# A change to a kernel

A Trainium2 kernel in raw Bass. Each change is traced through the code before it is run; then its result is given, and at the end why.

## The inputs

From the reference program:

~~~python
D_MODEL = 1024
BATCH = 1
SEQ = 256
DEPTH = 2
DEC_BATCH = 8
DEC_SEQ = 4
PAST_LEN = 1024
PAGE_SIZE = 128
HEAD_DIM = 64
A_HEADS = 6
A_BRANCHES = ((128, 1), (512, 4), (2048, 16))
A_MAX_WINDOW = 2048
B_HEADS = 10
B_KV_HEADS = 2
B_BLOCK = 256
B_TOPK = 3
Q_CHUNK = 128
C_WIDTH = 512
C_GROUP = 16
C_GROUPS = C_WIDTH // C_GROUP
C_STATE = 64
D_HEADS = 8
D_Q_LORA = 256
D_KV_LORA = 128
D_NOPE = 64
D_ROPE = 32
D_VDIM = 64
ROPE_THETA = 10000.0
P_HEADS = 8
P_NKEYS = 128
P_EXPERTS = P_NKEYS * P_NKEYS
P_DKEY = 256
P_TOPK = 16
P_CHUNK = 256
EPS = 1e-6
N_EVEN = (DEPTH + 1) // 2
N_ODD = DEPTH // 2
EVEN_IN = 3 * A_HEADS * HEAD_DIM + B_HEADS * HEAD_DIM + 2 * B_KV_HEADS * HEAD_DIM
EVEN_OUT = (A_HEADS + B_HEADS) * HEAD_DIM
ODD_IN = C_WIDTH + D_Q_LORA + D_KV_LORA + D_ROPE
ODD_OUT = C_WIDTH + D_HEADS * D_VDIM
kernel_name = 'hybrid_dilated_moba_s5_mla_peer_step'
F32 = jnp.float32
~~~

The reference program's inputs, by name, type and shape:

~~~text
x_prompt: float32 [1, 256, 1024]
x_sample: float32 [8, 4, 1024]
cache_a_k: float32 [1, 8, 1024, 6, 64]
cache_a_v: float32 [1, 8, 1024, 6, 64]
cache_b_k: float32 [1, 80, 128, 2, 64]
cache_b_v: float32 [1, 80, 128, 2, 64]
state_c_re: float32 [1, 8, 32, 64]
state_c_im: float32 [1, 8, 32, 64]
cache_d_ckv: float32 [1, 80, 128, 128]
cache_d_kpe: float32 [1, 80, 128, 32]
page_table: int32 [8, 8]
g_mix: float32 [2, 1024]
g_ffn: float32 [2, 1024]
ev_w_in: float32 [1, 1024, 2048]
ev_w_out: float32 [1, 1024, 1024]
ev_g_qa: float32 [1, 64]
ev_g_ka: float32 [1, 64]
ev_g_qb: float32 [1, 64]
ev_g_kb: float32 [1, 64]
od_w_in: float32 [1, 1024, 928]
od_w_out: float32 [1, 1024, 1024]
s5_a_re: float32 [1, 32, 64]
s5_a_im: float32 [1, 32, 64]
s5_log_dt: float32 [1, 32]
s5_b_re: float32 [1, 32, 64, 16]
s5_b_im: float32 [1, 32, 64, 16]
s5_c_re: float32 [1, 32, 16, 64]
s5_c_im: float32 [1, 32, 16, 64]
s5_d: float32 [1, 512]
s5_w_glu: float32 [1, 512, 512]
s5_b_glu: float32 [1, 512]
mla_g_cq: float32 [1, 256]
mla_g_ckv: float32 [1, 128]
mla_w_uq: float32 [1, 256, 768]
mla_w_uk: float32 [1, 128, 512]
mla_w_uv: float32 [1, 128, 512]
mla_g_qn: float32 [1, 64]
mla_g_qr: float32 [1, 32]
mla_g_kn: float32 [1, 64]
mla_g_kr: float32 [1, 32]
peer_w_q: float32 [2, 1024, 2048]
peer_k1: float32 [2, 8, 128, 128]
peer_k2: float32 [2, 8, 128, 128]
peer_u: float32 [2, 16384, 1024]
peer_v: float32 [2, 16384, 1024]
~~~

## The kernel

This version passes the check below. Parts that the changes do not touch are left out, as marked.

~~~python
import math
import numpy as np
import concourse.bass as bass
from concourse import mybir
from contextlib import ExitStack
F32 = mybir.dt.float32
F32R = mybir.dt.float32r
BF16 = mybir.dt.bfloat16
U32 = mybir.dt.uint32
I32 = mybir.dt.int32
ALU = mybir.AluOpType
ACT = mybir.ActivationFunctionType
AX = mybir.AxisListType.X
ds = bass.ds
P = 128
D = 1024
KC = D // P
SEQ, DEC_B, DEC_T = 256, 8, 4
NS = DEC_B * DEC_T
NT = SEQ + NS
TILES = ((0, P, 0), (1, P, P), (2, NS, SEQ))
PAST, PAGE = 1024, 128
PAGES = PAST // PAGE
HD = 64
AH, BH, BKV = 6, 10, 2
GQ = BH // BKV
NORMED = 2 * AH + BH + BKV
EVEN_IN, ODD_IN = 2048, 928
# ... lines 29 to 51 left out
EPS = 1e-6
# ... lines 53 to 61 left out
class Carver:
    def __init__(self, regions, base, size):
        self.region, self.size, self.at = regions[base], size, 0
    def skip_to(self, at):
        self.at = at
        return self
    def take(self, *shape, parts=P, dt=F32):
        n = int(np.prod(shape)) // (2 if dt is BF16 else 1)
        assert self.at + n <= self.size, (self.at, n, self.size)
        v = self.region[0:parts, self.at:self.at + n]
        self.at += n
        if dt is not F32:
            v = v.bitcast(dt)
        if len(shape) == 2:
            v = v.rearrange("p (a b) -> p a b", b=shape[1])
        if len(shape) == 3:
            v = v.rearrange("p (a b c) -> p a b c", b=shape[1], c=shape[2])
        if len(shape) == 4:
            v = v.rearrange("p (a b c d) -> p a b c d", b=shape[1], c=shape[2], d=shape[3])
        return v
def bc(ap, axis, n):
    shape = list(ap.shape)
    return ap.unsqueeze(axis).broadcast_to(shape[:axis] + [n] + shape[axis:])
def build(nc, I, O, stop=4):
    ctx = ExitStack()
    with ctx:
        sems = {}
        def sem(name):
            if name not in sems:
                sems[name] = ctx.enter_context(nc.semaphore(name))
            return sems[name]
        R1_0, R1_N = 6112, 19800
        R2_0, R2_N = R1_0 + R1_N, 19000
        RING_0, RING_N = R2_0 + R2_N, 8192
        base = (nc.sbuf_base + 31) // 32 * 32
        arena = {at: ctx.enter_context(nc.sbuf_tensor(name, [P, n], F32))
                 for name, at, n in (("keep", 0, R1_0), ("region1", R1_0, R1_N), ("region2", R2_0, R2_N), ("ring", RING_0, RING_N))}
        def tile_at(name, shape, at, dt=F32):
            return nc.alloc_sbuf_tensor_at(name, [P] + shape, dt, offset=base + 4 * at)[(slice(None),) * (1 + len(shape))]
        banks = [ctx.enter_context(nc.psum_tensor(f"bank{i}", [P, 512], F32)) for i in range(8)]
        keep = Carver(arena, 0, 6112)
        X = keep.take(3, D)
        HT = keep.take(KC, NT)
        ident = keep.take(P)
        iota = keep.take(NK)
        before = keep.take(NBLK, NBLK)
        group = keep.take(P)
        gain = keep.take(4, KC)
        ss = keep.take(3)
        rinv = keep.take(3)
# ... lines 112 to 115 left out
        assert keep.at <= 5960
        PTMP = Carver(arena, RING_0, RING_N).skip_to(7600).take(P)
        r1 = Carver(arena, R1_0, R1_N)
        W_IN0 = r1.take(KC, EVEN_IN)
        r1.skip_to(0)
        KA = r1.take(4, 3, AK)
        VA = r1.take(4, AKC, 3 * P)
        OT0 = r1.take(KC, NT)
        O0 = r1.take(2, D)
        r1.skip_to(17664)
        GAIN0 = r1.take(NORMED, HD)
        r1.skip_to(0)
        W_OUT = r1.take(KC, D)
        r2 = Carver(arena, R2_0, R2_N)
        Z = r2.take(3, EVEN_IN)
        QKT = r2.take(NORMED, NT, parts=HD)
        KVB = r2.take(2, PAGES, 2 * P)
        KVB2 = Carver(arena, R2_0, R2_N).skip_to(3 * EVEN_IN).take(2, PAGES, 2 * P)
        KVS = [KVB[:, 0], KVB[:, 1], KVB2[:, 0], KVB2[:, 1]]
        PTP = r2.take(2, 4, P)
        r2s = r2.at
# ... lines 137 to 143 stand in the diff
        PP_ = r3.take(2, 512)
        r3.skip_to(0)
        SS_ = r3.take(2, PAST + NS)
        PTS = r3.take(PAGES + 1, P)
        TBLA = r3.take(2, AK + NS)
        TBLB = r3.take(PAST)
        TBLBN = r3.take(4, NS)
        QBA = r3.take(3, DEC_B, 32)
        QBB = r3.take(DEC_B, 64)
        KNA = r3.take(3, NS)
        KNB = r3.take(NS)
        OS_ = r3.take(3 * P)
        SUNITS = [("a", 0), ("b", 0), ("b", 1), ("a", 1), ("b", 2), ("b", 3)]
        r2 = Carver(arena, R2_0, R2_N).skip_to(r2s + NORMED)
# ... lines 158 to 166 left out
        HID_AT, HT_AT = 5960, 3 * D
        HB = [HID_AT + k * ROWS * NT for k in range(5)]
        TAIL = HB[4]
        HID = tile_at("hidden_rows", [4, NT, ROWS], HID_AT)
        HTOKP = tile_at("h_tok_peer", [3, D], HB[0])
        W_Q4 = [tile_at(f"w_q{n}", [KC, 512], HB[1 + n // 2] + 4096 * (n % 2)) for n in range(4)]
        KEYS2 = [tile_at(f"keys{n}", [PH, NK], HB[1 + n] + 8192) for n in range(2)]
        QT = tile_at("peer_q_t", [2 * PH, NT], HB[3])
        tops = Carver(arena, R2_0, R2_N).skip_to(HB[3] + 2 * PH * NT - R2_0)
# ... lines 176 to 182 left out
        assert R2_0 + tops.at <= TAIL
# ... lines 184 to 189 left out
        U_AT = [TAIL, TAIL + D, TAIL + 2 * D, HT_AT]
        HIGH_AT = [TAIL + 3 * D, TAIL + 4 * D, HB[2]]
        HR_AT = TAIL + 5 * D
        US = [tile_at(f"u_slot{n}", [D], at) for n, at in enumerate(U_AT)]
        ULOW = [tile_at(f"u_low{n}", [D], at, F32R) for n, at in enumerate(U_AT)]
        UHIGH = [tile_at(f"u_high{n}", [D], at, F32R) for n, at in enumerate(HIGH_AT)]
        HR = tile_at("h_parts", [2, KC, NT], HR_AT, F32R)
        I1B = tile_at("i1_tokens", [3, P], HT_AT + D, BF16)
        I2T = tile_at("i2_pairs", [NT], HT_AT + D + 192)
        GT = tile_at("gate_pairs", [NT], HT_AT + D + 480)
        IDX = tile_at("v_rows", [NT], HT_AT + D + 768, U32)
        ROWF = tile_at("v_rows_f", [P], HT_AT + D + 1056)
        VS_AT = U_AT + HIGH_AT[0:2] + [HR_AT + D * n for n in (1, 2, 3)]
        VS_FREE = [NK - 4 + n + 1 for n in range(4)] + [NK - 1, NK] + 3 * [NK]
        VS = [tile_at(f"v_slot{n}", [D], at) for n, at in enumerate(VS_AT)]
        OH1 = tile_at("i1_one_hot", [2, 4, P], HR_AT)
        WZ = tile_at("weight_columns", [16, 63], HR_AT + 4 * D)
        ZEROS = tile_at("zeros", [P], HR_AT + 4 * D + 1008)
        ACTC = tile_at("picked", [2, 4], HR_AT + 4 * D + 1008 + P)
        assert HR_AT + 4 * D + 1008 + P + 8 <= 53208
        r1 = Carver(arena, R1_0, R1_N)
        W_IN1 = r1.take(KC, ODD_IN)
# ... lines 212 to 216 left out
        r1 = Carver(arena, R1_0, R1_N)
        BU = r1.take(2, SG2, NT)
        E = r1.take(2, SG2, SEQ)
# ... lines 220 to 238 left out
        W_OUTAB = Carver(arena, R1_0, R1_N).skip_to(ckp_at + 3 * PAGES * 2 * P).take(2, KC, 512)
        KPP1 = r1.take(PAGES, P)
        r2 = Carver(arena, R2_0, R2_N)
# ... lines 242 to 245 left out
        q_at = r2.at
        Q = r2.take(3, DH, DQK)
        OT1 = Carver(arena, R2_0, R2_N).skip_to(q_at).take(KC, NT)
        kc_at = r2.at
        KCAT = r2.take(2, DH, DQK)
        Y = Carver(arena, R2_0, R2_N).skip_to(kc_at).take(4, NT)
        kr_at = r2.at
        KR = r2.take(3, 512)
        ZG = Carver(arena, R2_0, R2_N).skip_to(kr_at).take(4, NT)
        QCT = r2.take(DH, NT, parts=DQK)
        vd_at = r2.at
        VD = r2.take(3, 512)
        SGM = Carver(arena, R2_0, R2_N).skip_to(vd_at).take(4, NT)
        kct_at = r2.at
        KCT = r2.take(DH, SEQ, parts=DQK)
        r2x = Carver(arena, R2_0, R2_N).skip_to(kct_at)
        BBD = r2x.take(2, SCH, 32)
        BSC = r2x.take(2, SCH, 32)
        r2x.skip_to(kct_at)
# ... lines 265 to 277 left out
        r3 = Carver(arena, RING_0, RING_N)
        HTOK1 = r3.take(3, D)
        GROW = r3.take(CQ + CKV + DR)
        GQN = r3.take(DN)
        GQR = r3.take(DR)
        GKN = r3.take(DN)
        GKNP = r3.take(1, parts=DN)
        COS = r3.take(3, DR // 2)
        SIN = r3.take(3, DR // 2)
        W_UK = r3.take(512)
        W_UV = r3.take(512)
        W_UKT = r3.take(DH, P, parts=DN)
        W_GLU = r3.take(4, 512)
        r3 = Carver(arena, RING_0, RING_N)
        RK = r3.take(2, PAST)
        SUMW = r3.take(4, DH * DEC_T)
        KPP0 = r3.take(PAGES, P)
        KPP = (KPP0, KPP1)
        r3.skip_to(0)
        W_UQ = r3.take(2, DH * DQK)
        RT = r3.take(4, DH, DR // 2)
        DB, AB = banks[0:4], banks[4:8]
        d_full, d_free, a_full, a_free = (sem(n) for n in ("dve_bank_full", "dve_bank_free", "act_bank_full", "act_bank_free"))
        block = ctx.enter_context(nc.Block())
        def live(n):
            return stop >= n
        def pages_of(queue, dst, src, b, name, first=0, count=PAGES):
            for j in range(count):
                at = b * PAGES + first + j
                page = queue.value_load(pages[0:1, at:at + 1], min_val=0, max_val=src.shape[0] - 1)
                queue.dma_start(dst[:, j, :], src[ds(page, 1), :, :].rearrange("a p n -> (a p) n")).then_inc(sem(name), 16)
        @block.sync
        def _(sp):
            nst = [0]
            def load(out, in_, name):
                sp.dma_start(out, in_).then_inc(sem(name), 16)
# ... lines 314 to 331 stand in the diff
                store(O[f"a_k_{s}"][a:b, :], Z[0:rows, t, 384:768])
                store(O[f"a_v_{s}"][a:b, :], Z[0:rows, t, VA0:QB0])
# ... lines 334 to 340 stand in the diff
                load(KA[:, b, :, :], I["cache_a_kt"][b], "ka_loaded")
                load(VA[:, b, :, :], I["cache_a_v"][b], "va_loaded")
            sp.wait_ge(sem("pages_loaded"), 16)
            pages_of(sp, KVS[1], I["pool_kv"], 1, "kvb_loaded1")
            sp.wait_ge(sem("prompt0_done"), 16)
            load(TBLA, I["tbla"], "tbls_loaded")
            load(TBLB, I["tblb"], "tbls_loaded")
            load(TBLBN, I["tblbn"], "tbls_loaded")
            sp.wait_ge(sem("q_spread"), 1)
            pages_of(sp, KVS[3], I["pool_kv"], 3, "kvb_loaded3")
            sp.wait_ge(sem("sample0_done"), 1)
# ... lines 352 to 377 left out
            if live(3):
# ... lines 379 to 396 left out
                sp.wait_ge(sem("h_ready"), 18)
                load(W_UQ, I["mla_w_uq"], "w_uq_loaded")
                sp.wait_ge(sem("latents_ready"), 3)
                for t, rows, _ in TILES:
# ... lines 401 to 481 left out
        def _(pe):
            nd, na = [0], [0]
            def to_dve():
                if nd[0] >= 4:
                    pe.wait_ge(d_free, nd[0] - 3)
                nd[0] += 1
                return DB[(nd[0] - 1) % 4]
            def to_act():
                if na[0] >= 4:
                    pe.wait_ge(a_free, na[0] - 3)
                na[0] += 1
                return AB[(na[0] - 1) % 4]
            def mm(out, pairs):
                for n, (lhsT, rhs) in enumerate(pairs):
                    ins = pe.matmul(out, lhsT, rhs, start=(n == 0), stop=(n == len(pairs) - 1))
                return ins
            def norm(k):
                tok = HTOKP if k % 2 else HTOK
                for t, rows, _ in TILES:
                    pe.wait_ge(sem("h_tok_ready"), 3 * k + t + 1)
                    for c in range(2):
                        bank = to_dve()
                        for j in range(4):
                            src = tok[0:rows, t, (4 * c + j) * P:(4 * c + j + 1) * P]
                            ins = pe.transpose(bank[:, j * P:j * P + rows], src, ident[0:rows, 0:rows])
                        ins.then_inc(d_full, 1)
            def prompt_attention(units, name, q_of, k_of, v_of, probs, pt):
                def scores(u):
# ... lines 510 to 515 left out
                    ins.then_inc(d_full, 1)
                def turn(n, u):
# ... lines 518 to 524 left out
                    ins.then_inc(a_full, 1)
                def values(n, u):
# ... lines 527 to 532 left out
                    ins.then_inc(d_full, 1)
# ... lines 534 to 540 left out
            def turn_tokens(src, t, rows, c0, c1, signal_ring):
                for c in range(c0, c1, 4):
# ... lines 543 to 545 left out
                    ins.then_inc(a_full if signal_ring is to_act else d_full, 1)
            def out_projection(l, OT):
                pe.wait_ge(sem(f"ot_ready{l}"), 1)
                for n in range(2):
# ... lines 550 to 555 left out
                    for t, rows, a in TILES:
                        bank = to_dve()
                        mm(bank[0:rows, :], [(OT[:, c, a:a + rows], w[:, c, :]) for c in range(KC)]).then_inc(d_full, 1)
            def peer(l):
                norm(2 * l + 1)
                pe.wait_ge(sem("h_ready"), 6 * (2 * l + 2))
                def quad_scores(c):
                    pe.wait_ge(sem(f"keys_loaded{c // 2}"), 16 * (l + 1))
                    pe.wait_ge(sem("peer_q_ready"), 16 * l + 4 * (c + 1))
                    for t in range(2):
# ... lines 566 to 569 left out
                        ins.then_inc(d_full, 1)
                for m in range(2 * PH):
# ... lines 572 to 574 left out
                    mm(bank[:, 0:NT], [(W_Q4[m // 4][:, c, m % 4 * P:m % 4 * P + P], HT[:, c, :]) for c in range(KC)]).then_inc(a_full, 1)
# ... lines 576 to 582 left out
                ins.then_inc(d_full, 1)
                def turn_route(t):
                    pe.wait_ge(sem("route_tok_ready"), 3 * l + t + 1)
                    bank = to_dve()
                    for j in range(3):
                        if t < 2:
                            ins = pe.transpose(bank[:, j * P:j * P + P], ROUTE[:, t, j, :], ident)
                        else:
                            for c in range(4):
                                R = slice(NS * c, NS * c + NS)
                                ins = pe.matmul(bank[R, j * P:j * P + NS], ROUTE[R, t, j, 0:2 * TOPK], ident[R, R], start=True, stop=True)
                    ins.then_inc(d_full, 1)
                def hidden(e):
# ... lines 596 to 602 left out
                    for c in range(KC):
# ... lines 604 to 606 left out
                        ins = pe.matmul(bank, ul, HR[:, 0, c, :], start=False, stop=(c == KC - 1))
                    ins.then_inc(sem("hidden_full"), 1)
                pe.wait_ge(a_free, na[0])
# ... lines 610 to 615 left out
                def clear(bank):
                    pe.matmul(bank[:, :], ZEROS, X[:, 1, 0:512], start=True, stop=False, skip_group_check=True)
                def spread_i1(q):
# ... lines 619 to 622 left out
                    for i in range(4):
                        out = banks[q % 2][:, i * P:i * P + P]
                        at = ident32[:, 4 * j + i:4 * j + i + 1] if kind == "sample" else ident16[:, 32 * i + j:32 * i + j + 1]
                        ins = pe.matmul(out, at.broadcast_to([P, P]), I1B[:, 2 if kind == "sample" else kind, :], start=True, stop=True)
# ... lines 627 to 636 left out
                def values(q):
# ... lines 638 to 646 left out
                    if kind == "sample":
                        for i in range(4):
                            w = WZ[:, 4 * (q % 4) + i, 31 - (4 * j + i):63 - (4 * j + i)]
                            for g in range(4):
                                ins = pe.matmul(banks[4][32 * g:32 * g + 32, 0:256], w, VS[(4 * q + i) % NVS][:, 256 * g:256 * g + 256],
                                                start=False, stop=False, skip_group_check=True)
                    else:
                        for h in range(2):
                            for i in range(4):
                                ins = pe.matmul(banks[6 - 2 * kind + h][32 * i:32 * i + 32, :], WZ[:, 4 * (q % 4) + i, 31 - j:63 - j],
                                                VS[(4 * q + i) % NVS][:, 512 * h:512 * h + 512], start=False, stop=False, skip_group_check=True)
                    ins.then_inc(sem("v_used"), 1)
                pe.wait_ge(d_free, nd[0])
                pe.wait_ge(sem("gelu_done"), (l + 1) * NK)
                pe.wait_ge(sem("zeros_ready"), l + 1)
                for k in (4, 6, 7):
                    clear(banks[k])
                for q in range(NGR + 2):
                    if q < NGR:
                        spread_i1(q)
                    if 1 <= q <= NGR:
# ... lines 668 to 681 stand in the diff
                pe.wait_ge(sem("heads_normed"), t + 1)
                for c in range(NORMED // 4):
                    bank = to_act()
                    for j in range(4):
                        col = normed_col(4 * c + j)
                        ins = pe.transpose(bank[0:HD, j * P:j * P + rows], Z[0:rows, t, col:col + HD], ident[0:rows, 0:rows])
                    ins.then_inc(a_full, 1)
            pe.wait_ge(sem("qkt_ready"), 18)
            units0 = [(p, qt) for p in range(8) for qt in range(2)]
            def q0(h, qt):
                return QKT[:, h if h < AH else 2 * AH + h - AH, qt * P:qt * P + P]
            def k0(h, nk):
                return QKT[:, AH + h if h < AH else 2 * AH + BH + (h - AH) // GQ, 0:nk]
            def v0(h, kt):
                col = VA0 + h * HD if h < AH else VB0 + (h - AH) // GQ * HD
                return Z[:, kt, col:col + HD]
            prompt_attention(units0, "prompt0", q0, k0, v0, PP_, PTP)
            pe.wait_ge(sem("prompt0_done"), 16)
            for t in range(2):
                turn_tokens(lambda c: O0[:, t, c * P:c * P + P], t, P, 0, 8, to_act)
            def sample_scores(kind, r):
                if kind == "a":
                    pe.wait_ge(sem("ka_loaded"), 4 * 16 * (r + 1))
                    for lo, hi in ((0, 512), (512, AK)):
                        bank = to_dve()
                        for i in range(4):
                            ins = mm(bank[32 * i:32 * i + 32, 0:hi - lo], [(QBA[:, c, 4 * r + i, :], KA[:, i, c, lo:hi]) for c in range(3)])
                        if hi == AK:
                            ins = mm(bank[:, AK - lo:AK - lo + NS],
                                     [(QBA[:, c, 4 * r:4 * r + 4, :].rearrange("p b e -> p (b e)"), KNA[:, c, :]) for c in range(3)])
                        ins.then_inc(d_full, 1)
                else:
                    for i in range(2):
                        pe.wait_ge(sem(f"kvb_loaded{2 * (r % 2) + i}"), 16 * PAGES * (r // 2 + 1))
                    for c in range(2):
                        bank = to_dve()
# ... lines 718 to 720 left out
                        ins.then_inc(d_full, 1)
                    bank = to_dve()
                    pe.matmul(bank[:, 0:NS], QBB[:, 2 * r:2 * r + 2, :].rearrange("p b e -> p (b e)"), KNB, start=True, stop=True).then_inc(d_full, 1)
            def sample_gate(r):
                pe.wait_ge(sem("gate_ready"), r + 1)
                bank = to_dve()
                pe.matmul(bank[:, 0:NBLK], group, GATE, start=True, stop=True).then_inc(d_full, 1)
            def sample_turn(n, kind):
                pe.wait_ge(sem("sample0_exp"), n + 1)
                chunks = AKC if kind == "a" else PAGES
                for c0 in range(0, chunks + 1, 4):
                    bank = to_act()
                    for c in range(c0, min(c0 + 4, chunks + 1)):
                        w = P if c < chunks else NS
                        ins = pe.transpose(bank[0:w, (c - c0) * P:(c - c0 + 1) * P], SS_[:, n % 2, c * P:c * P + w], ident)
                    ins.then_inc(a_full, 1)
            def sample_values(n, kind, r):
                pe.wait_ge(sem("sample0_pt"), n + 1)
                bank = to_dve()
                if kind == "a":
                    pe.wait_ge(sem("va_loaded"), 4 * 16 * (r + 1))
                    for i in range(4):
                        rows = slice(32 * i, 32 * i + 32)
                        ins = mm(bank[rows, 0:3 * P], [(PTS[:, k, rows], VA[:, i, k, :]) for k in range(AKC)] + [(PTS[0:NS, AKC, rows], Z[0:NS, 2, VA0:QB0])])
                else:
                    for i in range(2):
                        rows = slice(64 * i, 64 * i + 64)
                        ins = mm(bank[rows, 0:P], [(PTS[:, k, rows], KVS[2 * (r % 2) + i][:, k, P:2 * P]) for k in range(PAGES)]
                                 + [(PTS[0:NS, PAGES, rows], Z[0:NS, 2, VB0:EVEN_IN])])
                ins.then_inc(d_full, 1)
                pe.wait_ge(sem("sample0_sums"), n + 1)
                bank = to_dve()
                if kind == "a":
                    for h in range(AH):
                        ins = pe.matmul(bank[HD * (h % 2):HD * (h % 2) + HD, 16 * (h // 2):16 * (h // 2) + 16].rearrange("p (i t) -> p i t", t=DEC_T),
                                        OS_[:, HD * h:HD * h + HD], ident.rearrange("p (i e) -> p i e", e=32)[:, :, 4 * h:4 * h + 4], start=True, stop=True)
                else:
                    for j in range(BH):
                        g, hh = j // GQ, j % GQ
                        at = 32 * g + 4 * hh
                        ins = pe.matmul(bank[HD * (j % 2):HD * (j % 2) + HD, 8 * (j // 2):8 * (j // 2) + 8].rearrange("p (i t) -> p i t", t=DEC_T),
                                        OS_[:, HD * g:HD * g + HD], ident.rearrange("p (i e) -> p i e", e=64)[:, :, at:at + 4], start=True, stop=True)
                ins.then_inc(d_full, 1)
# ... lines 764 to 776 left out
            def odd():
                norm(2)
                pe.wait_ge(sem("h_ready"), 18)
                pe.wait_ge(sem("w_in1_loaded"), 16)
                for t, rows, a in TILES:
                    bank = to_act()
                    mm(bank[0:rows, 0:416], [(HT[:, c, a:a + rows], W_IN1[:, c, 512:928]) for c in range(KC)]).then_inc(a_full, 1)
                for m in range(4):
                    bank = to_act()
                    mm(bank[:, 0:NT], [(W_IN1[:, c, m * P:m * P + P], HT[:, c, :]) for c in range(KC)]).then_inc(a_full, 1)
                for t, rows, a in TILES:
# ... lines 788 to 791 left out
                    ins.then_inc(d_full, 1)
# ... lines 793 to 795 left out
                for t, rows, a in TILES:
                    for n in range(2):
                        bank = to_act()
                        mm(bank[0:rows, 0:384], [(CQT[:, c, a:a + rows], W_UQ[:, c, 384 * n:384 * n + 384]) for c in range(2)]).then_inc(a_full, 1)
                    for w in (W_UK, W_UV):
                        bank = to_act()
                        pe.matmul(bank[0:rows, :], CKT[:, a:a + rows], w, start=True, stop=True).then_inc(a_full, 1)
                for t, rows, a in TILES:
                    pe.wait_ge(sem("qk_ready"), t + 1)
                    for src in (Q, KCAT):
                        if src is KCAT and t == 2:
                            continue
                        for c in range(2):
# ... lines 809 to 811 left out
                            ins.then_inc(a_full, 1)
# ... lines 813 to 820 left out
                for k in range(2):
# ... lines 822 to 824 left out
                    ins.then_inc(a_full, 1)
                pe.wait_ge(sem("s5_bt_ready"), 2)
                pe.wait_ge(sem("sum_weights_ready"), 1)
                def key_norms(r):
                    total = None
                    for n in range(33):
                        if n < 32:
# ... lines 832 to 837 left out
                            ins.then_inc(a_full, 1)
                        if n >= 1:
# ... lines 840 to 845 left out
                            if n % 16 == 0:
                                pe.wait_ge(sem("key_squares_used"), 32 * r + n)
                                pe.nop().then_inc(d_full, 1)
                for hf in range(2):
                    for s in range(SG2 * hf, SG2 * hf + SG2):
                        rows = slice(32 * (s % 4), 32 * (s % 4) + 32)
                        for k in range(2):
                            bank = to_act()
                            pe.matmul(bank[:, 0:NT], BT[rows, k, s // 4, :], UT[rows, s // 4, :], start=True, stop=True).then_inc(a_full, 1)
                    key_norms(hf)
                    pe.wait_ge(sem("states_ready"), hf + 1)
                    for c in range(2 * hf, 2 * hf + 2):
# ... lines 858 to 862 left out
                        ins.then_inc(d_full, 1)
                pe.wait_ge(sem("zg_ready"), 4)
                for m in range(4):
                    bank = to_act()
                    mm(bank[:, 0:NT], [(W_GLU[:, c, m * P:m * P + P], ZG[:, c, :]) for c in range(4)]).then_inc(a_full, 1)
                pe.wait_ge(sem("qg_ready"), 1)
                bank = to_dve()
                for h in range(DH):
                    ins = pe.matmul(bank[:, h * NS:h * NS + NS], W_UKT[:, h, :], QG[:, h, :], start=True, stop=True)
                ins.then_inc(d_full, 1)
                pe.wait_ge(sem("qabs_ready"), 1)
                for r in range(2):
# ... lines 875 to 878 left out
                    for lat in (True, False):
                        for c in range(2):
                            bank = to_dve()
# ... lines 882 to 886 left out
                            ins.then_inc(d_full, 1)
                    bank = to_dve()
                    B = slice(4 * r, 4 * r + 4)
                    pe.matmul(bank[:, 0:NS], QABS[:, B].rearrange("p b h t -> p (b h t)"), CKT[:, SEQ:NT], start=True, stop=True)
                    pe.matmul(bank[:, NS:2 * NS], QPE[0:DR, B].rearrange("p b h t -> p (b h t)"), KPEN, start=True, stop=True)
                    for i in range(4):
                        ins = pe.matmul(bank[32 * i:32 * i + 32, 2 * NS:3 * NS], RKN[0:NS, :, :].rearrange("p h t -> p (h t)"), ident[0:NS, 0:NS], start=True, stop=True)
                    ins.then_inc(d_full, 1)
                    pe.wait_ge(sem("sd_exp"), r + 1)
                    for c0 in range(0, PAGES + 1, 4):
                        bank = to_act()
                        for c in range(c0, min(c0 + 4, PAGES + 1)):
                            w = P if c < PAGES else NS
                            ins = pe.transpose(bank[0:w, (c - c0) * P:(c - c0 + 1) * P], S_SD[:, c * P:c * P + w], ident)
                        ins.then_inc(a_full, 1)
                    pe.wait_ge(sem("sd_pt"), 3 * (r + 1))
                    bank = to_dve()
                    for i in range(4):
                        rows = slice(32 * i, 32 * i + 32)
                        ins = mm(bank[rows, 0:P], [(PT_SD[:, k, rows], CKP[:, slot[i], k, P:2 * P]) for k in range(PAGES)]
# ... lines 907 to 909 left out
                    pe.nop().then_inc(d_full, 1)
                    pe.wait_ge(sem("osd_ready"), r + 1)
                    bank = to_dve()
                    pe.transpose(bank[:, 0:P], OSD, ident).then_inc(d_full, 1)
                pe.wait_ge(sem("ct_ready"), 2)
                bank = to_dve()
                for h in range(DH):
                    ins = pe.matmul(bank[0:NS, h * HD:h * HD + HD], CT[:, h, :], W_UV[:, h * HD:h * HD + HD], start=True, stop=True)
                ins.then_inc(d_full, 1)
                pe.wait_ge(sem("o1_sample_ready"), 1)
                turn_tokens(lambda c: S_SD[0:NS, c * P:c * P + P], 2, NS, 0, 4, to_act)
# ... lines 921 to 926 left out
        def _(act):
            nf, chain, done = [0], [0], {}
            def full():
                act.wait_ge(a_full, nf[0] + 1)
                nf[0] += 1
                return AB[(nf[0] - 1) % 4]
            def link(ins):
                chain[0] += 1
                ins.then_inc(sem("act_step"), 1)
                act.wait_ge(sem("act_step"), chain[0])
            def copy_out(out, src, name):
                link(act.copy(out, src))
                act.nop().then_inc(a_free, 1)
# ... lines 940 to 951 stand in the diff
                act.activation(rinv, rinv, ACT.Sqrt).then_inc(sem("norm_rinv"), 1)
            def exps_prompt(units, name, src, dst, scale):
                for n in range(len(units) + 1):
                    if n < len(units):
                        pair, qt = units[n]
                        nk = P * (qt + 1)
                        act.wait_ge(sem(name + "_scores"), n + 1)
                        if n >= 4:
                            act.wait_ge(sem(name + "_done"), n - 3)
                        for hh in range(2):
                            ins = act.activation(dst[:, n % 2, hh * nk:hh * nk + nk], src[:, n % 2, hh * nk:hh * nk + nk], ACT.Exp,
                                                 bias=MX[:, n % 2, hh:hh + 1], scale=scale, accum_out=SUMS[:, n % 4, hh:hh + 1])
# ... lines 964 to 966 left out
                    if n >= 1:
# ... lines 968 to 971 left out
                        copy_out(pt[:, (n - 1) % 2, 0:2 * (qt + 1), :].rearrange("p a b -> p (a b)"), bank[:, 0:w], name + "_pt")
            def peer(l):
                norm(2 * l + 1)
                def u_high(e):
                    act.wait_ge(sem(f"u_loaded{e % 4}"), 16 * (l * (NK // 4) + e // 4 + 1))
                    act.copy(UHIGH[high_slot(e)], US[e % 4]).then_inc(sem("u_high"), 1)
# ... lines 978 to 981 left out
                for m in range(2 * PH):
                    copy_out(QT[:, m, :], full()[:, 0:NT], "peer_q_ready")
                    if m >= 13:
                        u_high(m - 13)
                for e in range(NK):
                    if e == EXPS_AT:
                        for t in range(3):
                            route_exp(t)
                    act.wait_ge(sem("hidden_full"), l * NK + e + 1)
                    for n in range(e + 1, NK):
                        if high_free_after(n) == e:
# ... lines 993 to 1007 stand in the diff
                for c in range(2):
                    copy_out(OT0[:, 4 * c:4 * c + 4, t * P:t * P + P], full()[:, :].rearrange("p (j n) -> p j n", n=P), "ot0_prompt")
            for n in range(len(SUNITS) + 1):
                if n >= 1:
                    chunks = AKC if SUNITS[n - 1][0] == "a" else PAGES
                    for c0 in range(0, chunks + 1, 4):
                        bank = full()
                        c1 = min(c0 + 4, chunks)
                        if c1 > c0:
                            link(act.copy(PTS[:, c0:c1, :].rearrange("p a b -> p (a b)"), bank[:, 0:(c1 - c0) * P]))
                        if c0 + 4 > chunks:
                            link(act.copy(PTS[0:NS, chunks, :], bank[0:NS, (chunks - c0) * P:(chunks - c0 + 1) * P]))
                        act.nop().then_inc(a_free, 1)
                    act.nop().then_inc(sem("sample0_pt"), 1)
# ... lines 1022 to 1027 left out
            act.nop().then_inc(sem("ot_ready0"), 1)
            if live(2):
                peer(0)
            def odd():
                norm(2)
                act.wait_ge(sem("odd_small_loaded"), 16 * 17)
                act.activation(S5P[:, 3, :], S5P[:, 2, :], ACT.Exp).then_inc(sem("s5_dt"), 1)
                for t, rows, a in TILES:
                    copy_out(Z2[0:rows, t, :], full()[0:rows, 0:416], "z2_ready")
# ... lines 1037 to 1040 left out
                for m in range(4):
                    copy_out(UT[:, m, :], full()[:, 0:NT], "ut_ready")
                    if m < 3:
                        rows = TILES[m][1]
                        act.wait_ge(sem("latent_var"), m + 1)
                        act.activation(ST8I[0:rows, m, 0:3], ST8[0:rows, m, 0:3], ACT.Sqrt).then_inc(sem("latent_rinv"), 1)
                for t, rows, a in TILES:
                    for n in range(2):
                        copy_out(Q[0:rows, t, 4 * n:4 * n + 4, :].rearrange("p a b -> p (a b)"), full()[0:rows, 0:384], "qkv_ready")
                    copy_out(KR[0:rows, t, :], full()[0:rows, :], "qkv_ready")
                    copy_out(VD[0:rows, t, :], full()[0:rows, :], "qkv_ready")
                    act.wait_ge(sem("qk_var"), t + 1)
                    act.activation(ST8I[0:rows, t, 0:24], ST8[0:rows, t, 0:24], ACT.Sqrt).then_inc(sem("qk_rinv"), 1)
                for t, rows, a in TILES:
                    for dst in (QCT, KCT):
                        if dst is KCT and t == 2:
                            continue
                        for c in range(2):
                            copy_out(dst[:, 4 * c:4 * c + 4, a:a + rows], full()[0:DQK, :].rearrange("p (j n) -> p j n", n=P)[:, :, 0:rows], "qct_ready")
                units = [(p, qt) for p in range(4) for qt in range(2)]
                exps_prompt(units, "prompt1", S_D, P_D, SCALE_D)
                for t in range(2):
                    copy_out(OT1[:, 4:8, t * P:t * P + P], full()[:, :].rearrange("p (j n) -> p j n", n=P), "ot1_prompt")
                for k in range(2):
                    copy_out(BT[:, k, :, :].rearrange("p a b -> p (a b)"), full()[:, :], "s5_bt_ready")
                for hf in range(2):
                    if hf == 1:
                        act.wait_ge(sem("y_ready"), 2)
                    for s in range(SG2):
                        for k in range(2):
                            copy_out(BU[:, k, s, :], full()[:, 0:NT], "bu_ready")
                    for n in range(32 * hf, 32 * hf + 32):
# ... lines 1073 to 1076 left out
                        act.nop().then_inc(a_free, 1)
                        act.nop().then_inc(sem("key_squares"), 1)
# ... lines 1079 to 1081 left out
                for m in range(4):
                    bank = full()
                    link(act.activation(SGM[:, m, :], bank[:, 0:NT], ACT.Sigmoid, bias=BGLU[:, m:m + 1]))
                    act.nop().then_inc(a_free, 1)
                    act.nop().then_inc(sem("sgm_ready"), 1)
                act.wait_ge(sem("key_vars"), 2)
                act.activation(RK, RK, ACT.Sqrt).then_inc(sem("key_roots"), 1)
                for r in range(2):
                    act.wait_ge(sem("sd_scores"), r + 1)
                    act.activation(S_SD, S_SD, ACT.Exp, bias=MX1[:, 0:1], scale=SCALE_D, accum_out=SUM1[:, 0:1]).then_inc(sem("sd_exp"), 1)
                    for c0 in range(0, PAGES + 1, 4):
# ... lines 1093 to 1097 left out
                        act.nop().then_inc(a_free, 1)
                        act.nop().then_inc(sem("sd_pt"), 1)
# ... lines 1100 to 1102 left out
                act.nop().then_inc(a_free, 1)
                act.wait_ge(sem("oc_ready"), 4)
                act.nop().then_inc(sem("ot_ready1"), 1)
# ... lines 1106 to 1110 left out
        def _(dve):
            nf, chain = [0], [0]
            def full():
                dve.wait_ge(d_full, nf[0] + 1)
                nf[0] += 1
                return DB[(nf[0] - 1) % 4]
            def free():
                dve.nop().then_inc(d_free, 1)
# ... lines 1119 to 1123 left out
            def link(ins):
                step(ins)
                settle()
            def say(name, n=1):
                dve.nop().then_inc(sem(name), n)
            def TT(out, a, b, op):
                link(dve.tensor_tensor(out, a, b, op))
            def TS(out, a, s1, s2, op0, op1=None):
                link(dve.tensor_scalar(out, a, s1, s2, op0, op1) if op1 is not None else dve.tensor_scalar(out, a, s1, None, op0))
            def STT(out, a, s, b, op0, op1):
                link(dve.scalar_tensor_tensor(out=out, in0=a, scalar=s, in1=b, op0=op0, op1=op1))
            def norm(k):
                dve.wait_ge(sem("squares_ready"), 3 * (k + 1))
                TS(rinv, ss, 1.0 / D, EPS, ALU.mult, ALU.add)
                link(dve.reciprocal(rinv, rinv))
                say("norm_var")
                dve.wait_ge(sem("norm_rinv"), k + 1)
                tok = HTOKP if k % 2 else HTOK
                for t, rows, _ in TILES:
                    TS(tok[0:rows, t, :], X[0:rows, t, :], rinv[0:rows, t:t + 1], None, ALU.mult)
                    say("h_tok_ready")
                for t, rows, a in TILES:
                    for c in range(2):
                        bank = full()
                        TT(HT[:, 4 * c:4 * c + 4, a:a + rows], bank[:, :].rearrange("p (j n) -> p j n", n=P)[:, :, 0:rows],
                           bc(gain[:, k, 4 * c:4 * c + 4], 2, rows), ALU.mult)
                        free()
                        say("h_ready")
# ... lines 1152 to 1200 left out
            def peer(l):
# ... lines 1202 to 1225 left out
                for t in range(3):
# ... lines 1227 to 1232 left out
                    for k in range(2):
                        TT(EQ[:, H].rearrange("p h k c -> p (h k) c"), bc(SELABF[:, k, H].rearrange("p h k -> p (h k)"), 2, TOPK),
                           bc(iota[:, 0:TOPK], 1, nh * TOPK), ALU.is_equal)
                        TT(EQ[:, H], EQ[:, H], bc(TOPIF[:, H, k, :], 2, TOPK), ALU.mult)
# ... lines 1237 to 1244 left out
                for t in range(3):
# ... lines 1246 to 1248 left out
                    link(dve.reciprocal(GSUM[:, H], GSUM[:, H]))
                    TT(gw, gw, bc(GSUM[:, H], 2, TOPK), ALU.mult)
                    say("route_tok_ready")
                for t, rows, a in TILES:
# ... lines 1253 to 1256 left out
                    free()
                    TS(IDX[:, a:a + rows], ROWF[:, 0:rows], float(l * NK * NK), None, ALU.add)
# ... lines 1259 to 1284 left out
                def add_tile(t, last):
                    dve.wait_ge(sem("v_used"), l * NGR + last + 1)
                    if t == 2:
                        for g in range(4):
                            x = X[0:NS, 2, 256 * g:256 * g + 256]
                            TT(x, x, banks[4][32 * g:32 * g + 32, 0:256], ALU.add)
                    else:
                        for h in range(2):
                            x = X[:, t, 512 * h:512 * h + 512]
                            TT(x, x, banks[6 - 2 * t + h][:, :], ALU.add)
                    say("x_tile_updated")
                lasts = {NS // 4 - 1: 2, NS // 4 + 31: 0, NS // 4 + 63: 1}
                for q in range(NGR + 2):
                    if q < NGR:
                        one_hot(q)
                    if 1 <= q <= NGR:
                        weights(q - 1)
                    if q - 2 in lasts:
                        add_tile(lasts[q - 2], q - 2)
# ... lines 1304 to 1322 stand in the diff
                link(dve.tensor_reduce(RS24[R], SQ[R], AX, ALU.add))
                TS(RS24[R], RS24[R], 1.0 / HD, EPS, ALU.mult, ALU.add)
                link(dve.reciprocal(RS24[R], RS24[R]))
                say("heads_var")
                dve.wait_ge(sem("heads_rinv"), t + 1)
                for lo, hi, z in parts:
                    zh = z.rearrange("p (h d) -> p h d", d=HD)
                    TT(zh, zh, bc(RS24[R, lo:hi], 2, HD), ALU.mult)
                    TT(zh, zh, GAIN0[R, lo:hi, :], ALU.mult)
                say("heads_normed")
            dve.wait_ge(sem("tbl0_loaded"), 16)
            dve.wait_ge(sem("qkt_ready"), 18)
            def tables0(s, bank, pair, qt, nk):
                at = 0 if qt == 0 else 256
                STT(s, bank[:, 0:2 * nk], SCALE_AB, TBL0[:, pair, at:at + 2 * nk], ALU.mult, ALU.add)
# ... lines 1338 to 1340 left out
            for h in range(AH):
                half_ = slice(64 * (h % 2), 64 * (h % 2) + 64)
                step(dve.tensor_copy(QBA[half_, h // 2, :, 4 * h:4 * h + 4], QKT[:, h, SEQ:NT].rearrange("p (b t) -> p b t", t=DEC_T)))
                step(dve.tensor_copy(KNA[half_, h // 2, :], QKT[:, AH + h, SEQ:NT]))
            for j in range(BH):
                g, hh = j // GQ, j % GQ
                step(dve.tensor_copy(QBB[64 * g:64 * g + 64, :, 32 * g + 4 * hh:32 * g + 4 * hh + 4],
                                     QKT[:, 2 * AH + j, SEQ:NT].rearrange("p (b t) -> p b t", t=DEC_T)))
            for g in range(BKV):
                step(dve.tensor_copy(KNB[64 * g:64 * g + 64, :], QKT[:, 2 * AH + BH + g, SEQ:NT]))
# ... lines 1351 to 1353 left out
            def sample_first(n, kind, r):
                S = SS_[:, n % 2]
                if kind == "a":
                    for lo, hi in ((0, 512), (512, AK + NS)):
                        bank = full()
                        STT(S[:, lo:hi], bank[:, 0:hi - lo], SCALE_AB, TBLA[:, r, lo:hi], ALU.mult, ALU.add)
                        free()
                else:
                    for c in range(2):
# ... lines 1363 to 1365 left out
                        free()
# ... lines 1367 to 1370 left out
                    free()
                    bank = full()
                    link(dve.tensor_copy(GATE, bank[:, 0:NBLK]))
                    free()
                    mine, other = bc(GATE, 2, NBLK), bc(GATE, 1, NBLK)
# ... lines 1376 to 1380 left out
                    TS(RANK, RANK, 3.0, -BIG, ALU.is_ge, ALU.mult)
                    ps = S[:, 0:PAST].rearrange("p (n k) -> p n k", k=BLK)
                    TT(ps, ps, bc(RANK, 2, BLK), ALU.add)
# ... lines 1384 to 1386 left out
            def sample_second(n, kind, r):
                dve.wait_ge(sem("sample0_exp"), n + 1)
                total = SUM1[:, n % 2:n % 2 + 1]
                link(dve.reciprocal(total, total))
                w = 3 * P if kind == "a" else P
                bank = full()
                TS(OS_[:, 0:w], bank[:, 0:w], total, None, ALU.mult)
                free()
                say("sample0_sums")
                bank = full()
                if kind == "a":
                    link(dve.tensor_copy(OT0[:, 0:3, SEQ + 16 * r:SEQ + 16 * r + 16], bank[:, 0:48].rearrange("p (c n) -> p c n", c=3)))
# ... lines 1399 to 1426 left out
            def odd():
# ... lines 1428 to 1514 left out
                def tables1(s, bank, pair, qt, nk):
                    at = 0 if qt == 0 else P
# ... lines 1517 to 1650 left out
def lay_out(x):
# ... lines 1652 to 1717 left out
    for h in range(nh):
        fn = a_bias if h < AH else b_bias
        for qt in range(2):
            nk = P * (qt + 1)
            at = (0 if qt == 0 else 256) + (h % 2) * nk
# ... lines 1723 to 1780 left out
    ins = {n: nc.dram_tensor(f"in_{n}", a.shape, mybir.dt.from_np(a.dtype), kind="ExternalInput").ap() for n, a in arrays.items()}
# ... lines 1782 to 1791 left out
~~~

## The check

Each version is built for the chip and then run in the instruction-level simulator with its race detector on. The run must end, and the outputs must be finite and agree with the reference within bounds. A version can fail by a data race, a semaphore race, a deadlock, NaN or inf, wrong values, a read of memory that it has not written, or a refusal by the build. The simulator fills memory that was never written with NaN and refuses most reads of bytes that still belong to an earlier tile.

## Change 1, to the kernel above

~~~diff
--- before.py
+++ after.py
@@ -137,7 +137,10 @@
         RS24 = r2.take(NORMED)
         r3 = Carver(arena, RING_0, RING_N)
         HTOK = r3.take(3, D)
-        SQ = r3.take(NORMED, HD)
+        norm0 = Carver(arena, R2_0, R2_N).skip_to(3 * EVEN_IN + NORMED * NT)
+        HTOK0 = norm0.take(3, D)
+        SQ = norm0.take(NORMED, HD)
+        assert norm0.at <= r2s
         r3.skip_to(0)
         TBL0 = r3.take(8, 768)
         SP_ = r3.take(2, 512)
@@ -314,18 +317,20 @@
             def store(out, in_):
                 sp.dma_start(out, in_).then_inc(sem("stored"), 16)
                 nst[0] += 16
-            load(X[:, 0, :], I["x_prompt"][0:P, :], "x_loaded")
-            load(X[:, 1, :], I["x_prompt"][P:SEQ, :], "x_loaded")
-            load(X[0:NS, 2, :], I["x_sample"], "x_loaded")
-            load(ident, I["ident"], "const_loaded")
+            load(X[:, 0, :], I["x_prompt"][0:P, :], "x_loaded0")
+            load(ident, I["ident"], "ident_loaded")
+            load(X[:, 1, :], I["x_prompt"][P:SEQ, :], "x_loaded1")
+            load(gain, I["gain"], "gain_loaded")
+            load(X[0:NS, 2, :], I["x_sample"], "x_loaded2")
+            load(W_IN0[:, :, 0:512], I["ev_w_in"][:, :, 0:512], "w_in0_loaded0")
             load(iota, I["iota"], "const_loaded")
-            load(gain, I["gain"], "const_loaded")
             load(group, I["group"], "const_loaded")
             load(before, I["before"], "const_loaded")
             load(pages, I["page_table"], "pages_loaded")
-            for n in range(4):
+            for n in range(1, 4):
                 load(W_IN0[:, :, 512 * n:512 * n + 512], I["ev_w_in"][:, :, 512 * n:512 * n + 512], f"w_in0_loaded{n}")
             load(GAIN0, I["gain0"].partition_broadcast(P), "gain0_loaded")
+            load(TBL0, I["tbl0"], "tbl0_loaded")
             def even_stores(t, rows):
                 s = "prompt" if t < 2 else "sample"
                 a, b = (t * P, t * P + P) if t < 2 else (0, NS)
@@ -334,7 +339,6 @@
                 store(O[f"b_k_{s}"][a:b, :], Z[0:rows, t, KB0:VB0])
                 store(O[f"b_v_{s}"][a:b, :], Z[0:rows, t, VB0:EVEN_IN])
             sp.wait_ge(sem("heads_normed"), 3)
-            load(TBL0, I["tbl0"], "tbl0_loaded")
             for t, rows, _ in TILES:
                 even_stores(t, rows)
             for b in range(4):
@@ -668,14 +672,35 @@
                         pick(q - 1)
                     if q >= 2:
                         values(q - 2)
-            pe.wait_ge(sem("const_loaded"), 80)
-            norm(0)
+            pe.wait_ge(sem("ident_loaded"), 16)
+            for t in range(2):
+                pe.wait_ge(sem(f"x_loaded{t}"), 16)
+                for c in range(2):
+                    bank = to_dve()
+                    for j in range(4):
+                        ins = pe.transpose(bank[:, j * P:j * P + P], X[:, t, (4 * c + j) * P:(4 * c + j + 1) * P], ident)
+                    ins.then_inc(d_full, 1)
+            for t in range(2):
+                pe.wait_ge(sem("h_ready"), 2 * (t + 1))
+                for n in range(4):
+                    pe.wait_ge(sem(f"w_in0_loaded{n}"), 16)
+                    bank = to_act()
+                    mm(bank[:, :], [(HT[:, c, t * P:t * P + P], W_IN0[:, c, 512 * n:512 * n + 512]) for c in range(KC)]).then_inc(a_full, 1)
+                if t == 0:
+                    pe.wait_ge(sem("h_tok_ready"), 3)
+                    for c in range(2):
+                        bank = to_dve()
+                        for j in range(4):
+                            ins = pe.transpose(bank[:, j * P:j * P + NS], HTOK0[0:NS, 2, (4 * c + j) * P:(4 * c + j + 1) * P], ident[0:NS, 0:NS])
+                        ins.then_inc(d_full, 1)
             pe.wait_ge(sem("h_ready"), 6)
-            for n in range(4):
-                pe.wait_ge(sem(f"w_in0_loaded{n}"), 16)
-                for t, rows, a in TILES:
-                    bank = to_act()
-                    mm(bank[0:rows, :], [(HT[:, c, a:a + rows], W_IN0[:, c, 512 * n:512 * n + 512]) for c in range(KC)]).then_inc(a_full, 1)
+            bank = to_act()
+            for c in range(KC):
+                for g in range(4):
+                    ins = pe.matmul(bank[NS * g:NS * g + NS, :], HT[:, c, SEQ:NT], W_IN0[:, c, 512 * g:512 * g + 512], start=(c == 0), stop=(c == KC - 1),
+                                    skip_group_check=True)
+            ins.then_inc(a_full, 1)
+            pe.wait_ge(sem("const_loaded"), 48)
             def normed_col(h):
                 return h * HD if h < 2 * AH else QB0 + (h - 2 * AH) * HD
             for t, rows, a in TILES:
@@ -940,12 +965,13 @@
                 act.nop().then_inc(sem(name), 1)
             def norm(k):
                 if k == 0:
-                    act.wait_ge(sem("x_loaded"), 48)
                     act.wait_ge(sem("ss_set"), 1)
                 else:
                     act.wait_ge(sem("x_updated"), k)
-                tok = HTOKP if k % 2 else HTOK
+                tok = HTOK0 if k == 0 else HTOKP if k % 2 else HTOK
                 for t, rows, _ in TILES:
+                    if k == 0:
+                        act.wait_ge(sem(f"x_loaded{t}"), 16)
                     ins = act.activation(tok[0:rows, t, :], X[0:rows, t, :], ACT.Square, accum_out=ss[0:rows, t:t + 1])
                     ins.then_inc(sem("squares_ready"), 1)
                 act.wait_ge(sem("norm_var"), k + 1)
@@ -993,15 +1019,28 @@
                             u_high(n)
                     act.activation(HID[:, e // ROWS, :, e % ROWS], banks[4 + e % 4][:, 0:NT], ACT.Gelu_apprx_tanh).then_inc(sem("gelu_done"), 1)
             norm(0)
-            for n in range(4):
-                for t, rows, a in TILES:
-                    copy_out(Z[0:rows, t, 512 * n:512 * n + 512], full()[0:rows, :], "z_ready")
-            for t, rows, a in TILES:
+            def heads_root(t):
+                rows = TILES[t][1]
                 act.wait_ge(sem("heads_var"), t + 1)
                 act.activation(RS24[0:rows, :], RS24[0:rows, :], ACT.Sqrt).then_inc(sem("heads_rinv"), 1)
+            for t in range(2):
+                for n in range(4):
+                    link(act.activation(Z[:, t, 512 * n:512 * n + 512], full()[:, :], ACT.Copy, scale=rinv[:, t:t + 1]))
+                    act.nop().then_inc(a_free, 1)
+                    act.nop().then_inc(sem("z_ready"), 1)
+                    if (t, n) == (1, 0):
+                        heads_root(0)
+            bank = full()
+            for g in range(4):
+                link(act.copy(Z[0:NS, 2, 512 * g:512 * g + 512], bank[NS * g:NS * g + NS, :]))
+            act.nop().then_inc(a_free, 1)
+            act.nop().then_inc(sem("z_ready"), 4)
+            heads_root(1)
             for t, rows, a in TILES:
                 for c in range(NORMED // 4):
                     copy_out(QKT[:, 4 * c:4 * c + 4, a:a + rows], full()[0:HD, :].rearrange("p (j n) -> p j n", n=P)[:, :, 0:rows], "qkt_ready")
+                if t == 0:
+                    heads_root(2)
             units0 = [(p, qt) for p in range(8) for qt in range(2)]
             exps_prompt(units0, "prompt0", SP_, PP_, 1.0)
             for t in range(2):
@@ -1304,19 +1343,36 @@
                 say("x_updated")
             link(dve.memset(ss, 1.0))
             say("ss_set")
-            dve.wait_ge(sem("x_loaded"), 48)
-            dve.wait_ge(sem("const_loaded"), 80)
-            norm(0)
+            dve.wait_ge(sem("gain_loaded"), 16)
+            def turned(t):
+                rows, a = TILES[t][1:]
+                for c in range(2):
+                    bank = full()
+                    TT(HT[:, 4 * c:4 * c + 4, a:a + rows], bank[:, :].rearrange("p (j n) -> p j n", n=P)[:, :, 0:rows],
+                       bc(gain[:, 0, 4 * c:4 * c + 4], 2, rows), ALU.mult)
+                    free()
+                    say("h_ready")
+            turned(0)
+            turned(1)
+            dve.wait_ge(sem("squares_ready"), 3)
+            TS(rinv, ss, 1.0 / D, EPS, ALU.mult, ALU.add)
+            link(dve.reciprocal(rinv, rinv))
+            say("norm_var")
+            dve.wait_ge(sem("norm_rinv"), 1)
+            TS(HTOK0[0:NS, 2, :], X[0:NS, 2, :], rinv[0:NS, 2:3], None, ALU.mult)
+            say("h_tok_ready", 3)
+            turned(2)
+            dve.wait_ge(sem("const_loaded"), 48)
             TT(PTMP, ident, iota, ALU.mult)
             step(dve.tensor_reduce(pcol, PTMP, AX, ALU.add))
             link(dve.tensor_copy(ident16, ident))
             TT(PTMP[:, 0:2 * NS], ident[:, 0:2 * NS], ident[:, 2 * NS:], ALU.add)
             TT(ident32, PTMP[:, 0:NS], PTMP[:, NS:2 * NS], ALU.add)
             dve.wait_ge(sem("gain0_loaded"), 16)
-            dve.wait_ge(sem("z_ready"), 12)
             half = NORMED // 2
             for t, rows, a in TILES:
                 R = slice(0, rows)
+                dve.wait_ge(sem("z_ready"), 4 * (t + 1))
                 parts = ((0, half, Z[R, t, 0:half * HD]), (half, NORMED, Z[R, t, QB0:QB0 + half * HD]))
                 for lo, hi, z in parts:
                     TT(SQ[R, lo:hi, :].rearrange("p h d -> p (h d)"), z, z, ALU.mult)
~~~

### Trace

1. The hunks in order.
   - Layout: `HTOK0` and `SQ` are carved in region 2 from column 3*2048 + 24*288 = 13056. `SQ` leaves the ring.
   - Sync queue: `x_loaded` splits into three names, and `ident_loaded` and `gain_loaded` are new. `const_loaded` now totals 48, the `w_in0_loaded0` load moves up, and the `TBL0` load no longer follows `heads_normed`.
   - PE: it transposes raw `X` for tiles 0 and 1 and `HTOK0` for tile 2. Matmuls run per tile, with the sample tile packed into one bank.
   - ACT norm: `HTOK0` for k = 0, with per-tile load waits.
   - ACT after norm: `Z` is written with `scale=rinv[:, t:t+1]`, and `heads_root` is interleaved.
   - DVE: `turned`, `rinv`, one sample `TS`, and `z_ready` waited per tile.

2. Layout space. `Z` takes 6144, `QKT` 6912 (to 13056), `KVB` 2*8*256 = 4096 (to 17152), and `PTP` 1024 (to 18176 = `r2s`). `HTOK0` covers 13056..16128 and `SQ` 16128..17664, so the assert holds. `RS24` starts at `r2s`, outside both. `KVB[:, 1]` (15104..17152) is filled by the sync queue only after `heads_normed` 3, which follows the last `SQ` read. `KVB[:, 0]` (13056..15104) overlaps `HTOK0` tiles 0 and 1; its loading queue and its gate are in left-out lines, so nothing is settled there.

3. Early `TBL0`. It fills ring 0..6144. The ring's `HTOK` (0..3072) is not used for k = 0 on ACT, PE or DVE any more, and `SQ` has left. `PTMP` sits at 7600. The load meets no printed access of its bytes before `tbl0_loaded`.

4. Semaphore totals. `const_loaded` is incremented by iota, group and before: 3*16 = 48, matching both printed waits. `ident` reaches PE through `ident_loaded`. DVE reads `ident` into `PTMP` after `turned(0)`, whose `d_full` came from PE transposes behind that wait. DVE reads `X` tile 2 after `squares_ready` 3, behind ACT's `x_loaded2`. Left-out waits on the old names cannot be checked.

5. Does the start deadlock? PE fills DVE banks 0..3 for tiles 0 and 1. DVE frees them and brings `h_ready` to 4, then waits for `squares_ready` 3, which ACT gives from the loads alone. DVE raises `norm_var`, ACT raises `norm_rinv`, and DVE raises `h_tok_ready` by 3. PE has issued tile 0's four matmul groups into ACT banks with no free wait, then transposes the sample with `d_free` 1 and 2 already met. For tile 1 it needs `a_free` 1..4, given by ACT's tile 0 copies. That chain advances.

6. Does `heads_root(0)` stall? ACT reaches it after five copies. `z_ready` is then 5, DVE needs 4, and `turned(2)` needs only PE's transposes issued before tile 1. DVE raises `heads_var`. PE's tile 1 groups at na = 5..7 need `a_free` 2..4, already given. The sample group at na = 8 needs 5, given before the root. `heads_root(1)` needs `z_ready` 8. `heads_root(2)` needs 12, and the nop of +4 brings 8 to 12. PE's tile 0 head transposes need only `heads_normed` 1. No cycle appears.

7. Sample packing. Four groups of 32 rows go to partitions 32g of one bank, each with `start` at c = 0. The Trainium skill's page on PSUM makes the written bits clear per bank and quadrant, so one group's start leaves the other three alone; each g accumulates c = 0..7. ACT reads rows 32g after a single `a_full`, attached to the last matmul (c = 7, g = 3), and matmuls complete in order. ACT reads PSUM and writes SBUF fp32, which is legal. This place holds.

8. Algebra. `HT` for tiles 0 and 1 holds X times gain without the row factor, and each token's factor commutes with the projection, so scaling row p of `Z` by `rinv[p, t]` gives the same product. Tile 2 is scaled before turning and copied plainly. The values agree, provided `rinv` is final when read.

9. Is `rinv` final when ACT reads it? The last line of ACT's `norm(0)` is `act.activation(rinv, rinv, ACT.Sqrt).then_inc(sem("norm_rinv"), 1)`, with no `link` and no wait by ACT on `norm_rinv`. The next ACT instructions are `full()`, i.e. `act.wait_ge(a_full, 1)`, then `act.activation(Z[:, 0, 0:512], bank, ACT.Copy, scale=rinv[:, 0:1])`. The old plain copies never touched `rinv`; this is a new read by the engine that writes it.

10. Could `a_full` 1 carry the order indirectly? It comes from PE's matmul for t = 0, n = 0. PE waited there on `h_ready` 2 and `w_in0_loaded0`. `h_ready` 2 comes from DVE's `turned(0)`, which precedes `squares_ready` 3 and `norm_var` in DVE's program. Nothing in that chain waits for `norm_rinv`. The first wait that would carry it is PE's `h_tok_ready` 3, issued after all four tile 0 matmul groups. The `link` after the copy waits on `act_step` 1, raised by the copy itself, after its read. So at least the first scaled copy reads `rinv` unordered with the Sqrt's write.

11. Does the in-order ACT queue close it? The Trainium skill's VectorE page, on the DRAIN, reports that without a semaphore a ScalarE accumulator output used as the next op's `scale` operand is read stale, and that back-to-back order does not make such a read safe. The kernel's own `link` waits on ACT's completions for the same reason. The pair stays open on every schedule: the missing wait is structural, whatever time the matmul takes.

12. Weighing. The certain fault is the Sqrt write of `rinv` against the `scale` read of `rinv` in the first tile 0 copy, met early. The possible overlap of `KVB[:, 0]` with `HTOK0` would also be a race, but rests on left-out lines. Deadlock, space and the packed bank hold on the printed lines. The forecast is that the race detector reports an unordered read-after-write on `rinv`.

Verdict before the run: it fails with a data race (chance of passing: 7 in 100).

### Result

The version failed with a data race.

~~~text
RaceCondition: Single-core race (core 0)
READ(keep) without proper synchronization with prior op WRITE(keep) which is Activation instruction #4, but this READ is only synchronized with Activation instructions through #3.
Prior Instruction I-19578 : ACT Activation wait:S[norm_var]>=1 out=[dt.float32@keep_set+5811:[[6112, 128], [1, 3]]] in=[dt.float32@keep_set+5811:[[6112, 128], [1, 3]], 0, 1, 0] func=ActivationFunctionType.Sqrt  update:S[norm_rinv]++1
Current Instruction I-19580 : ACT Activation wait:S[act_bank_full]>=1 out=[dt.float32@region2_set:[[19000, 128], [1, 512]]] in=[dt.float32@bank4_set:[[512, 128], [1, 512]], 0, dt.float32@keep_set+5811:[[6112, 128], [1, 1]], 0] func=ActivationFunctionType.Copy  update:S[act_step]++1
~~~

## Trying a fix

Steps 9 to 11 found this fault. I-19578 is the Sqrt that writes `rinv` at keep+5811 and raises `norm_rinv`; I-19580 is the first scaled copy, waiting only on `act_bank_full` 1. ACT must wait for `norm_rinv` 1 before any scaled copy; one wait covers both prompt tiles.

~~~diff
--- before.py
+++ after.py
@@ -1020,4 +1020,5 @@
                     act.activation(HID[:, e // ROWS, :, e % ROWS], banks[4 + e % 4][:, 0:NT], ACT.Gelu_apprx_tanh).then_inc(sem("gelu_done"), 1)
             norm(0)
+            act.wait_ge(sem("norm_rinv"), 1)
             def heads_root(t):
                 rows = TILES[t][1]
~~~

The Sqrt itself raises `norm_rinv`, so the wait orders its write before all eight scaled reads. It adds no cycle: the Sqrt needs only `norm_var`, which DVE raises without any ACT bank copy, and no count or space total moves. The remaining risk is left-out code: a load of `KVB[:, 0]` over `HTOK0`, or a wait on the old `x_loaded` or `const_loaded` 80. That keeps the forecast a moderate pass. Chance of passing: 68 in 100.

The patched version passed the check.

The run confirms that the wait on `norm_rinv` closes the reported race and that no second fault lay behind it in the check; the patched version was not run on a chip. The patch cures the fault. ACT now holds its first scaled copy until the Sqrt completes, which gives up only that overlap. The early loads, the raw transposes and the packed sample bank stay. The printed lines show no other place to mend.

## Why change 1 failed

The rule is that a same-engine read-after-write with no explicit drain between needs a semaphore, from the message and the Trainium skill's VectorE page. In the original kernel `copy_out` never read `rinv`; its reader was DVE, behind `dve.wait_ge(sem("norm_rinv"), k + 1)`. That page measured stale `scale` operands taken from a ScalarE accumulator output on trn2. Here the operand is a plain output, so a stale scale on a chip, when the bank is already full, is inferred and not measured.

The trace in hindsight. The forecast before the first run was right, and by the true cause; steps 9 and 10 decided it.

Step 5 is false in "which ACT gives from the loads alone": ACT also waits for `ss_set` 1, which DVE says before its `gain_loaded` wait, so the chain still advances. Step 6 is false in "need only `heads_normed` 1": the tile 0 head transposes also stand behind `const_loaded` 48 and the `a_free` waits of `to_act`. The loads give the first; the sample copy brings `a_free` to 9, and the last two of the six groups need 10 and 11, which ACT's own tile 0 `QKT` copies give, so there is still no cycle.

Step 2 left the overlap of `KVB[:, 0]` with `HTOK0` open, and step 4 the left-out waits on the old names. The patched version keeps the same layout and names and passed, so the check finds no fault there. The same pass settles the order of the queues in step 6 and the packed sample bank of step 7 for the simulator.

To carry over. When a change moves the use of a per-row factor onto the engine that computes it, check that this engine, before the first `scale` read, has an explicit drain or waits on the producing instruction's semaphore or on one whose increment is itself ordered after that instruction's completion; queue order and an unrelated bank-full wait do not cover it.
